# A change to a kernel

A Trainium2 kernel in Tile for eight cores. Each change is traced through the code before it is run; then its result is given, and at the end why.

## The inputs

From the reference program:

~~~python
D_MODEL = 1024
BATCH = 1
SEQ = 256
DEPTH = 1
D_MIX = D_MODEL
MOBA_HEADS = 8
MOBA_HEAD_DIM = 64
MOBA_WIDTH = MOBA_HEADS * MOBA_HEAD_DIM
MOBA_BLOCK = 256
MOBA_TOPK = 3
MOBA_QCHUNK = 128
ROPE_THETA = 500000.0
ROPE_DIM = MOBA_HEAD_DIM // 4
DN_HEADS = 4
DN_KEY_DIM = 128
DN_VAL_DIM = 128
DN_QK_WIDTH = DN_HEADS * DN_KEY_DIM
DN_WIDTH = DN_HEADS * DN_VAL_DIM
DN_CONV = 4
DN_CONV_CH = 2 * DN_QK_WIDTH + DN_WIDTH
DN_CHUNK = 64
IN_SPLITS = (MOBA_WIDTH, MOBA_WIDTH, MOBA_WIDTH, MOBA_WIDTH,
             DN_QK_WIDTH, DN_QK_WIDTH, DN_WIDTH, DN_WIDTH, DN_HEADS, DN_HEADS)
D_IN = sum(IN_SPLITS)
NORM_EPS = 1e-6
NEG_INF = -1e30
kernel_name = "hymba_moba_gated_deltanet_layer"
_drawn_inputs = setup_float32
def setup_float32(seed: int = 0) -> dict:
    key = jax.random.key(0)
    ks = jax.random.split(key, 12)
    f32 = jnp.float32
    nrm = lambda k_, shape: jax.random.normal(k_, shape, f32)
    x = nrm(ks[0], (BATCH, SEQ, D_MODEL))
    c = nrm(ks[1], (BATCH, D_MODEL))
    ada_w = nrm(ks[2], (DEPTH, D_MODEL, 3 * D_MODEL)) * (0.5 * D_MODEL ** -0.5)
    ada_b = 0.01 * nrm(ks[3], (DEPTH, 3 * D_MODEL))
    pre_norm_w = 1.0 + 0.02 * nrm(ks[4], (DEPTH, D_MODEL))
    post_norm_w = 1.0 + 0.02 * nrm(ks[5], (DEPTH, D_MODEL))
    w_in = nrm(ks[6], (DEPTH, D_MODEL, D_IN)) * D_MODEL ** -0.5
    conv_w = nrm(ks[7], (DEPTH, DN_CONV, DN_CONV_CH)) * DN_CONV ** -0.5
    a_log = jnp.log(jax.random.uniform(ks[8], (DEPTH, DN_HEADS), f32, 1.0, 16.0))
    dt = jnp.exp(jax.random.uniform(ks[9], (DEPTH, DN_HEADS), f32, math.log(0.001), math.log(0.1)))
    dt_bias = dt + jnp.log(-jnp.expm1(-dt))
    dn_norm_w = 1.0 + 0.02 * nrm(ks[10], (DEPTH, DN_VAL_DIM))
    w_out = nrm(ks[11], (DEPTH, D_MIX, D_MODEL)) * D_MIX ** -0.5
    return {"x": x, "c": c, "ada_w": ada_w, "ada_b": ada_b, "pre_norm_w": pre_norm_w,
            "post_norm_w": post_norm_w, "w_in": w_in, "conv_w": conv_w, "a_log": a_log,
            "dt_bias": dt_bias, "dn_norm_w": dn_norm_w, "w_out": w_out}
def setup_float32(seed=0):
    import zlib
    import numpy as np
    out = dict(_drawn_inputs(seed))
    spreads = {}
    factors = {'ada_b': 4.716, 'pre_norm_w': 6.122, 'post_norm_w': 22.603, 'dn_norm_w': 27.97}
    for name, (base, spread) in spreads.items():
        noise = np.random.default_rng([zlib.crc32(name.encode()), seed]).standard_normal(out[name].shape)
        drawn = base * np.exp(spread * noise) if base else spread * noise
        out[name] = __import__('jax').numpy.asarray(drawn.astype(out[name].dtype))
    for name, factor in factors.items():
        out[name] = (out[name] * factor).astype(out[name].dtype)
    return out
def setup_inputs():
    return {k: jnp.asarray(v).astype(jnp.bfloat16) for k, v in setup_float32(0).items()}
~~~

## The kernel

This version passes the check below.

~~~python
import numpy as np
import ml_dtypes
import concourse.bass as bass
from concourse import mybir
BF = mybir.dt.bfloat16
F32 = mybir.dt.float32
ACT = mybir.ActivationFunctionType
OP = mybir.AluOpType
AX = mybir.AxisListType
GROUPS = [list(range(8))]
NEG = -1e30
def input_shard_spec():
    eight = ("core_a", "core_b", "hbm")
    return {"c": (None, eight), "ada_w": (None, eight, None)}
def _consts():
    i = np.arange(128)
    r, c = i[:, None], i[None, :]
    ident = np.eye(128)
    upper = (r <= c).astype(np.float64)
    same = (r // 16) == (c // 16)
    bd = same.astype(np.float64)
    m_in = (same & (r > c)).astype(np.float64)
    m_int = (same & (r < c)).astype(np.float64)
    m_off = (~same & (r > c)).astype(np.float64)
    m_caus = np.where(r >= c, 0.0, NEG)
    i16 = ((i[:, None] % 16) == np.arange(16)[None, :]).astype(np.float64)
    perm = np.zeros((128, 128))
    for base in (0, 64):
        for a in range(8):
            perm[base + a + 8, base + a] = 1.0
            perm[base + a, base + a + 8] = 1.0
    blk = ((r % 32) == (c % 32)).astype(np.float64)
    t = np.arange(256, dtype=np.float64)
    inv = np.power(500000.0, -np.arange(0, 16, 2, dtype=np.float64) / 16.0)
    ang = t[None, :] * inv[:, None]
    cos = np.ones((128, 256))
    sin = np.zeros((128, 256))
    for base in (0, 64):
        cos[base : base + 8] = np.cos(ang)
        cos[base + 8 : base + 16] = np.cos(ang)
        sin[base : base + 8] = -np.sin(ang)
        sin[base + 8 : base + 16] = np.sin(ang)
    a = np.concatenate([upper, 1.0 - upper, -upper, m_in, m_int, m_off, bd, i16], axis=1)
    b = np.concatenate([m_caus, perm, blk, cos, sin], axis=1)
    f = lambda z: z.astype(ml_dtypes.bfloat16)
    return f(ident), f(a), f(b)
def kernel(tc, ins, outs):
    nc = tc.nc
    out = outs[0]
    ci, ca, cbm = _consts()
    ci_d = nc.inline_tensor(ci, name="ci")
    ca_d = nc.inline_tensor(ca, name="ca")
    cb_d = nc.inline_tensor(cbm, name="cbm")
    PE, DVE, SC, GP = nc.tensor, nc.vector, nc.scalar, nc.gpsimd
    ld = nc.sync.dma_start
    with tc.sbuf_pool(name="sb", bufs=1) as sb, tc.psum_pool(name="ps", bufs=1) as psp, tc.manual_schedule():
        bk = [psp.tile([128, 512], F32, name=f"bank{i}") for i in range(8)]
        def st(shape, dt=BF, name=None):
            return sb.tile(list(shape), dt, name=name)
        def mm(o, l, r, a=True, z=True, **kw):
            PE.matmul(o, lhsT=l, rhs=r, start=a, stop=z, **kw)
        wz = st([128, 512], name="wz")
        DVE.memset(wz[:], 0.0)
        def warm(b, n):
            for _ in range(n):
                mm(b[:], wz[:, 0:128], wz[:])
        def coll(out_t):
            h = tc.collective(replica_groups=GROUPS, shared_outs=[out_t], sems=1)
            return h, h.__enter__()
        ada = st([128, 3072], name="ada")
        ld(out=ada[:, 0:1024], in_=ins["ada_w"][0, :, 0:1024])
        c_sb = st([128, 1], name="c_sb")
        SC.dma_start(out=c_sb[:], in_=ins["c"][0, :].rearrange("(p o) -> p o", o=1))
        ld(out=ada[:, 1024:2048], in_=ins["ada_w"][0, :, 1024:2048])
        SC.preload_act_table_set("natural_log_exp_and_others")
        x_sb = st([128, 2, 1024], name="x_sb")
        xr = ins["x"][0, :, :].rearrange("(t p) d -> p t d", p=128)
        ld(out=x_sb[:, 0, :], in_=xr[:, 0, :])
        ld(out=x_sb[:, 1, :], in_=xr[:, 1, :])
        Ic = st([128, 128], name="Ic")
        ld(out=Ic[:], in_=ci_d[:, :])
        I = Ic[:]
        rows = st([44, 128], name="rows")
        ld(out=rows[12:36, :], in_=ins["ada_b"][0, :].rearrange("(m p) -> m p", p=128))
        ld(out=rows[36:44, :], in_=ins["pre_norm_w"][0, :].rearrange("(m p) -> m p", p=128))
        pid = nc.sync.partition_id()
        par = pid % 2
        hd = pid // 2
        h128 = hd * 128
        wr = ins["w_in"][0, :, :].rearrange("(c p) n -> p c n", p=128)
        wg = st([128, 8, 5], name="wg")
        A = st([128, 912], name="A")
        Bc = st([128, 896], name="Bc")
        w1 = st([128, 8, 384], name="w1")
        w2 = st([128, 8, 128], name="w2")
        w3 = st([128, 8, 192], name="w3")
        wo = st([128, 8, 1024], name="wo")
        xg = st([128, 256], name="xg")
        mhalf = st([128, 2], F32, name="mhalf")
        GP.memset(mhalf[:], -0.5)
        phalf = st([128, 2], F32, name="phalf")
        GP.memset(phalf[:], 0.5)
        epsx = st([128, 1], F32, name="epsx")
        GP.memset(epsx[:], 1e-6)
        one1 = st([128, 1], name="one1")
        GP.memset(one1[:], 1.0)
        ONE1 = one1[:]
        mq = st([128, 256], name="mq")
        mk = st([128, 256], name="mk")
        GP.memset(mq[64:128, :], 0.0)
        GP.memset(mk[64:128, :], 0.0)
        pad = st([128, 3, 259], name="pad")
        GP.memset(pad[:, :, 0:3], 0.0)
        mall = st([128, 8, 16], F32, name="mall")
        h1, cc1 = coll(mall[:])
        gpid = GP.partition_id()
        ghd = gpid // 2
        gh128 = ghd * 128
        dpar = DVE.partition_id() % 2
        cw3 = ins["conv_w"][0, :, :].rearrange("t (g n) -> t g n", g=3)
        GP.dma_start(out=rows[0:12, :], in_=cw3[:, :, bass.ds(gh128, 128)])
        adt = st([128, 2], name="adt")
        GP.dma_start(out=adt[:, 0:1], in_=ins["a_log"][:, bass.ds(ghd, 1)].to_broadcast([128, 1]))
        GP.dma_start(out=adt[:, 1:2], in_=ins["dt_bias"][:, bass.ds(ghd, 1)].to_broadcast([128, 1]))
        UPP, LOW, NUPP = A[:, 0:128], A[:, 128:256], A[:, 256:384]
        M_IN, M_INT, M_OFF, BD = A[:, 384:512], A[:, 512:640], A[:, 640:768], A[:, 768:896]
        I16 = A[:, 896:912]
        M_CAUS, PERM, BLK = Bc[:, 0:128], Bc[:, 128:256], Bc[:, 256:384]
        COS, SIN = Bc[:, 384:640], Bc[:, 640:896]
        ec = st([128, 1], F32, name="ec")
        SC.activation(ec[:], c_sb[:], ACT.Exp, scale=-1.0)
        DVE.tensor_scalar(ec[:], ec[:], 1.0, None, OP.add)
        DVE.reciprocal(ec[:], ec[:])
        scb = st([128, 1], name="scb")
        DVE.tensor_tensor(scb[:], ec[:], c_sb[:], OP.mult)
        pmod = bk[4]
        warm(bk[7], 7)
        for m in range(16):
            mm(pmod[:, m : m + 1], ada[:, 128 * m : 128 * m + 128], scb[:])
        mpart = st([128, 16], F32, name="mpart")
        hold = DVE.tensor_copy(mpart[:], pmod[:, 0:16])
        ssx = st([128, 2], F32, name="ssx")
        junk = st([128, 1024], F32, name="junk")
        junk2 = st([128, 1024], F32, name="junk2")
        rsx = st([128, 2], F32, name="rsx")
        lnx = st([128, 2], F32, name="lnx")
        dgx = st([128, 2, 128], name="dgx")
        def xln(t):
            SC.activation(lnx[:, t : t + 1], ssx[:, t : t + 1], ACT.Ln, scale=1.0 / 1024, bias=bx[:, t : t + 1])
            SC.activation(rsx[:, t : t + 1], lnx[:, t : t + 1], ACT.Exp, scale=-0.5)
        def xmm(t):
            for c in range(8):
                o = 256 * (c % 2) + 128 * t
                mm(bk[c // 2][:, o : o + 128], x_sb[:, t, 128 * c : 128 * c + 128], dgx[:, t, :])
        warm(bk[7], 6)
        inc = cc1.remote_dma_broadcast_einops(mall[:], mpart[:], remote_sem=cc1.sems[0], repeat="R p f -> S p R f")
        first = ld(out=wg[:], in_=wr[:, :, bass.ds(hd + 4096, 5)])
        tc.add_manual_dep(
            first.ins, hold.ins.name,
            mybir.DependencyInfo(mybir.DependencyClass.Sync, mybir.DependencyReason.DATA), reason="order",
        )
        ld(out=w1[:, 0:4, 0:128], in_=wr[:, 0:4, bass.ds(h128 + 2560, 128)])
        ld(out=w1[:, 4:8, 0:128], in_=wr[:, 4:8, bass.ds(h128 + 2560, 128)])
        ld(out=w1[:, :, 256:384], in_=wr[:, :, bass.ds(h128 + 3072, 128)])
        ld(out=A[:, 0:384], in_=ca_d[:, 0:384])
        ld(out=A[:, 384:912], in_=ca_d[:, 384:912])
        ld(out=w2[:, :, 0:64], in_=wr[:, :, bass.ds(pid * 64, 64)])
        ld(out=w2[:, :, 64:128], in_=wr[:, :, bass.ds(pid * 64 + 512, 64)])
        ld(out=Bc[:], in_=cb_d[:, :])
        ld(out=w1[:, :, 128:256], in_=wr[:, :, bass.ds(h128 + 2048, 128)])
        ld(out=w3[:, :, 0:64], in_=wr[:, :, bass.ds(pid * 64 + 1024, 64)])
        ld(out=w3[:, :, 64:128], in_=wr[:, :, bass.ds(pid * 64 + 1536, 64)])
        ld(out=w3[:, :, 128:192], in_=wr[:, :, bass.ds(pid * 64 + 3584, 64)])
        dnw = st([128, 1], name="dnw")
        ld(out=dnw[64:128, :], in_=ins["dn_norm_w"][0, bass.ds(par * 64, 64)].rearrange("(p o) -> p o", o=1))
        ld(out=ada[:, 2048:3072], in_=ins["ada_w"][0, :, 2048:3072])
        wsrc = ins["w_out"][0, :, :].rearrange("(s r p) n -> s p r n", s=2, p=64)
        ld(out=wo[0:64, :, :], in_=wsrc[0])
        for g in range(4):
            ld(out=xg[32 * g : 32 * g + 32, :], in_=ins["x"][0, bass.ds(pid * 32, 32), 256 * g : 256 * g + 256])
        pnw = st([128, 256], name="pnw")
        for g in range(4):
            ld(
                out=pnw[32 * g : 32 * g + 32, :],
                in_=ins["post_norm_w"][:, 256 * g : 256 * g + 256].to_broadcast([32, 256]),
            )
        cc1.wait_inc(cc1.sems[0], inc, acquire=[mall[:]])
        h1.__exit__(None, None, None)
        msum = st([128, 16], F32, name="msum")
        bx = st([128, 2], F32, name="bx")
        cut = [576, 560]
        rms = lambda t: SC.activation(
            junk[:, 0 : cut[t]], x_sb[:, t, 0 : cut[t]], ACT.Square, accum_out=ssx[:, t : t + 1]
        )
        def rms2(t):
            z = x_sb[:, t, cut[t] : 1024]
            DVE.scalar_tensor_tensor(
                junk2[:, cut[t] : 1024], z, 1.0, z, OP.mult, OP.mult, accum_out=bx[:, t : t + 1]
            )
            DVE.tensor_scalar(bx[:, t : t + 1], bx[:, t : t + 1], 1.0 / 1024, 1e-6, OP.mult, OP.add)
        rms(0)
        rms2(0)
        GP.tensor_scalar(rsx[:, 0:1], ssx[:, 0:1], 1.0 / 1024, bx[:, 0:1], OP.mult, OP.add)
        GP.tensor_tensor(rsx[:, 0:1], rsx[:, 0:1], mhalf[:, 0:1], OP.pow)
        rms(1)
        rms2(1)
        xln(1)
        DVE.tensor_scalar(dgx[:, 0, :], I, rsx[:, 0:1], None, OP.mult)
        prow = bk[4][:, 64:108]
        mm(prow, rows[:], I[0:44, 0:44])
        pc = st([128, 44], F32, name="pc")
        DVE.tensor_copy(pc[:], prow)
        DVE.tensor_reduce(msum[:], mall[:].rearrange("p r f -> p f r"), AX.X, OP.add)
        DVE.tensor_scalar(dgx[:, 1, :], I, rsx[:, 1:2], None, OP.mult)
        DVE.tensor_tensor(msum[:], msum[:], pc[:, 12:28], OP.add)
        xmm(0)
        xmm(1)
        DVE.scalar_tensor_tensor(msum[:, 8:16], msum[:, 8:16], 1.0, pc[:, 36:44], OP.add, OP.mult)
        ea = st([128, 1], F32, name="ea")
        SC.activation(ea[:], adt[:, 0:1], ACT.Exp)
        dtf = st([128, 1], F32, name="dtf")
        GP.tensor_copy(dtf[:], adt[:, 1:2])
        dgw = st([128, 12, 128], name="dgw")
        def tap(j):
            GP.tensor_scalar(dgw[:, j, :], I, pc[:, j : j + 1], None, OP.mult)
        for g3 in (1, 2):
            for t in range(4):
                tap(3 * t + g3)
        tap(0)
        tap(3)
        hT = st([128, 8, 256], name="hT")
        pg = bk[5]
        pk, pv, pq = bk[6][:, 0:256], bk[7][:, 0:256], bk[7][:, 256:512]
        order = [0, 2, 1, 3, 4, 6, 5, 7]
        for n, c in enumerate(order):
            src = bk[c // 2][:, 256 * (c % 2) : 256 * (c % 2) + 256]
            sc, sh = msum[:, 8 + c : 9 + c], msum[:, c : c + 1]
            if n % 2 == 0:
                DVE.tensor_scalar(hT[:, c, :], src, sc, sh, OP.mult, OP.add)
            else:
                SC.activation(hT[:, c, :], src, ACT.Identity, scale=sc, bias=sh)
            for t in range(2):
                mm(
                    pg[:, 8 * t : 8 * t + 5], hT[:, c, 128 * t : 128 * t + 128], wg[:, c, :],
                    n == 0 and t == 0, n == 7 and t == 1,
                )
            mm(pk, w1[:, c, 0:128], hT[:, c, :], n == 0, n == 7)
        def proj_f(p, w, lo, c0=0, c1=8):
            for c in range(c0, c1):
                mm(p, w[:, c, lo : lo + 128], hT[:, c, :], c == 0, c == 7)
        def conv(o, j, t0=0, t1=4):
            for t in range(t0, t1):
                mm(o, dgw[:, 3 * t + [2, 1, 0][j], :], pad[:, j, t : t + 256], t == 0, t == 3)
        ck, cv, cq = bk[4][:, 0:256], bk[6][:, 0:256], bk[7][:, 256:512]
        pgv = pg[:, 0:16].rearrange("p (t f) -> p t f", t=2)
        au = st([128, 2], F32, name="au")
        u = st([128, 2], F32, name="u")
        beta = st([128, 2], F32, name="beta")
        SC.activation(au[:], pgv[:, :, 4], ACT.Abs, bias=dtf[:])
        SC.activation(u[:], pgv[:, :, 4], ACT.Identity, bias=dtf[:])
        SC.activation(au[:], au[:], ACT.Exp, scale=-1.0)
        SC.activation(beta[:], pgv[:, :, 0], ACT.Exp, scale=-1.0)
        SC.activation(au[:], au[:], ACT.Ln, bias=1.0)
        SC.preload_act_table_set("exp_and_others")
        DVE.tensor_copy(pad[:, 1, 3:259], pk)
        proj_f(pv, w1, 256, 0, 4)
        conv(ck, 1)
        proj_f(pv, w1, 256, 4, 5)
        g = st([128, 2], F32, name="g")
        gh = st([128, 2], name="gh")
        gl = st([128, 2], name="gl")
        DVE.tensor_scalar(u[:], u[:], 0.0, ea[:], OP.max, OP.mult)
        DVE.scalar_tensor_tensor(g[:], au[:], ea[:], u[:], OP.mult, OP.add)
        DVE.scalar_tensor_tensor(gh[:], au[:], ea[:], u[:], OP.mult, OP.add)
        DVE.tensor_tensor(gl[:], g[:], gh[:], OP.subtract)
        DVE.tensor_scalar(beta[:], beta[:], 1.0, None, OP.add)
        DVE.reciprocal(beta[:], beta[:])
        wide = lambda z: z.to_broadcast([128, 128])
        pX = bk[1]
        for b in range(2):
            o = pX[:, 128 * b : 128 * b + 128]
            for i, gg in enumerate((gh, gl)):
                mm(o, wide(gg[:, b : b + 1]), UPP, i == 0, False)
                mm(o, NUPP, wide(gg[:, b : b + 1]), False, i == 1)
        proj_f(pv, w1, 256, 5, 8)
        pm = bk[5][:, 256:512]
        proj_f(pm, w2, 0, 0, 3)
        th = [st([128, 256], F32, name=f"th{j}") for j in range(3)]
        act = st([128, 3, 256], name="act")
        vT, kT, qT = act[:, 0, :], act[:, 1, :], act[:, 2, :]
        aX = st([128, 256], F32, name="aX")
        SC.activation(th[1][:], ck, ACT.Tanh, scale=0.5)
        SC.activation(aX[:], pX[:, 0:256], ACT.Abs)
        DVE.scalar_tensor_tensor(kT, th[1][:], 1.0, ck, OP.add, OP.mult)
        E = st([128, 2, 128], name="E")
        fl = lambda z: z.rearrange("p a b -> p (a b)")
        SC.activation(fl(E[:]), aX[:], ACT.Exp, scale=-1.0)
        SC.copy(pad[:, 0, 3:259], pv)
        pA = bk[2]
        k0, k1 = kT[:, 0:128], kT[:, 128:256]
        mm(pA[:, 0:128], k0, k0)
        mm(pA[:, 128:256], k1, k1)
        mm(pA[:, 256:384], k1, k0)
        ksq = st([128, 256], name="ksq")
        DVE.tensor_tensor(ksq[:], kT, kT, OP.mult)
        pS = bk[3][:, 64:66]
        for t in range(2):
            mm(pS[:, t : t + 1], ksq[:, 128 * t : 128 * t + 128], ONE1)
        pR, pT, pC = bk[0][:, 0:128], bk[0][:, 128:256], bk[0][:, 384:386]
        for i, gg in enumerate((gh, gl)):
            mm(pR, wide(gg[:, 0:1]), LOW, i == 0, i == 1)
        for i, gg in enumerate((gh, gl)):
            mm(pT, wide(gg[:, 1:2]), UPP, i == 0, i == 1)
        for i, gg in enumerate((gh, gl)):
            mm(pC[:, 0:1], UPP, gg[:, 1:2], i == 0, i == 1)
        for i, gg in enumerate((gh, gl)):
            mm(pC[:, 1:2], LOW, gg[:, 0:1], i == 0, i == 1)
        proj_f(pm, w2, 0, 3, 6)
        bc2 = lambda m: m.unsqueeze(1).to_broadcast([128, 2, 128])
        DIN = st([128, 2, 128], name="DIN")
        DOFF = st([128, 2, 128], name="DOFF")
        DVE.tensor_tensor(DIN[:], E[:], bc2(M_IN), OP.mult)
        sk = st([128, 2], F32, name="sk")
        K = st([128, 2, 128], name="K1")
        T = st([128, 2, 128], name="T1")
        ss = st([128, 2], F32, name="ss")
        pAd = pA[:, 0:256].rearrange("p (a b) -> p a b", a=2)
        DVE.tensor_scalar(sk[:], pS, 4e-6, None, OP.add)
        DVE.tensor_tensor(K[:], pAd, DIN[:], OP.mult)
        DVE.reciprocal(ss[:], sk[:])
        DVE.scalar_tensor_tensor(ss[:], ss[:], -1.0, beta[:], OP.mult, OP.mult)
        cb = st([128, 2], F32, name="cb")
        SC.activation(cb[:], pC, ACT.Copy, scale=-1.0)
        s_ = lambda b: ss[:, b : b + 1]
        sbc = ss[:].unsqueeze(2).to_broadcast([128, 2, 128])
        bT, bK, bR, bY = bk[1], bk[4], bk[3], bk[2]
        def scaled(T):
            DVE.tensor_tensor(T[:], bT[:, 0:256].rearrange("p (a b) -> p a b", a=2), sbc, OP.mult)
        for b in range(2):
            mm(bT[:, 128 * b : 128 * b + 128], K[:, b, :], I)
        scaled(T)
        DVE.tensor_tensor(DOFF[:], E[:], bc2(M_OFF), OP.mult)
        KO = st([128, 2, 128], name="KO")
        DVE.tensor_tensor(KO[:], pAd, DOFF[:], OP.mult)
        proj_f(pm, w2, 0, 6, 8)
        proj_f(pq, w1, 128, 0, 3)
        tap(6)
        tap(9)
        bs = st([128, 2], F32, name="bs")
        GP.tensor_scalar(bs[:], sk[:], 0.25, None, OP.mult)
        GP.tensor_tensor(bs[:], bs[:], phalf[:], OP.pow)
        DX = st([128, 256], name="DX")
        SC.activation(DX[:, 0:128], pR, ACT.Exp, scale=-1.0, bias=cb[:, 0:1])
        SC.activation(DX[:, 128:256], pT, ACT.Exp, scale=-1.0, bias=cb[:, 1:2])
        qk = st([128, 256], name="qk")
        SC.copy(qk[:], pm)
        qc = st([128, 256], name="qc")
        rt = st([128, 256], name="rt")
        qp = st([128, 256], name="qp")
        GP.tensor_tensor(qc[:], qk[:], COS, OP.mult)
        DTm = st([128, 3, 128], name="DTm")
        def tk_mm(T, K, wantT=True):
            if wantT:
                for b in range(2):
                    mm(bT[:, 128 * b : 128 * b + 128], K[:, b, :], T[:, b, :])
            for b in range(2):
                mm(bK[:, 128 * b : 128 * b + 128], T[:, b, :], K[:, b, :])
        def tk_ev(i):
            K = st([128, 2, 128], name=f"K{i}")
            T = st([128, 2, 128], name=f"T{i}")
            SC.copy(fl(K[:]), bK[:, 0:256])
            scaled(T)
            return T, K
        def rt_mm(K, RT):
            for b in range(2):
                mm(bR[:, 16 * b : 16 * b + 16], K[:, b, :], RT(b))
        def rt_ev(RT, nm):
            r = st([128, 2, 16], name=nm)
            for b in range(2):
                DVE.scalar_tensor_tensor(r[:, b, :], bR[:, 16 * b : 16 * b + 16], s_(b), RT(b), OP.mult, OP.add)
            return r
        ptm = bk[0][:, 0:384]
        def proj_t(t, c0=0, c1=8):
            for c in range(c0, c1):
                mm(ptm[:, 192 * t : 192 * t + 192], hT[:, c, 128 * t : 128 * t + 128], w3[:, c, :], c == 0, c == 7)
        tk_mm(T, K)
        rt_mm(K, lambda b: I16)
        conv(cv, 0, 0, 2)
        prm = bk[5][:, 0:256]
        mm(prm, PERM, qk[:])
        conv(cv, 0, 2, 4)
        T2, K2 = tk_ev(2)
        RT1 = rt_ev(lambda b: I16, "RT1")
        SC.copy(qp[:], prm)
        GP.tensor_tensor(rt[:], qp[:], SIN, OP.mult)
        SC.activation(th[0][:], cv, ACT.Tanh, scale=0.5)
        GP.tensor_tensor(mq[0:64, :], qc[0:64, :], rt[0:64, :], OP.add)
        GP.tensor_tensor(mk[0:64, :], qc[64:128, :], rt[64:128, :], OP.add)
        GP.tensor_tensor(DTm[:, 0::2, :], E[:], bc2(UPP), OP.mult)
        GP.tensor_copy(DTm[:, 1, :], DX[:, 128:256])
        dnc = st([128, 1], F32, name="dnc")
        GP.memset(dnc[0:64, :], 0.5)
        GP.tensor_scalar(dnc[64:128, :], dnw[64:128, :], -0.5 * 128**0.5, None, OP.mult)
        cf32 = st([128, 256], F32, name="cf32")
        GP.tensor_copy(cf32[:, 0:128], I)
        GP.tensor_copy(cf32[:, 128:256], BLK)
        IF, BLKF = cf32[:, 0:128], cf32[:, 128:256]
        tk_mm(T2, K2)
        rt_mm(K2, lambda b: RT1[:, b, :])
        proj_f(pq, w1, 128, 3, 7)
        T4, K4 = tk_ev(4)
        RT2 = rt_ev(lambda b: RT1[:, b, :], "RT2")
        DVE.scalar_tensor_tensor(vT, th[0][:], 1.0, cv, OP.add, OP.mult)
        tk_mm(T4, K4, False)
        rt_mm(K4, lambda b: RT2[:, b, :])
        proj_f(pq, w1, 128, 7, 8)
        proj_t(0, 0, 2)
        pV = bk[6][:, 0:256]
        for t in range(2):
            mm(pV[:, 128 * t : 128 * t + 128], vT[:, 128 * t : 128 * t + 128], I)
        K8 = st([128, 2, 128], name="K8")
        SC.copy(fl(K8[:]), bK[:, 0:256])
        RT4 = rt_ev(lambda b: RT2[:, b, :], "RT4")
        SC.copy(pad[:, 2, 3:259], pq)
        BKt = st([128, 3, 128], name="BKt")
        DVE.tensor_tensor(BKt[:, 2, :], pA[:, 256:384], DX[:, 0:128], OP.mult)
        rt_mm(K8, lambda b: RT4[:, b, :])
        gall = st([128, 8, 8], F32, name="gall")
        h2, cc2 = coll(gall[:])
        pgt = bk[2][:, 480:488]
        for m in range(8):
            mm(pgt[:, m : m + 1], ada[:, 2048 + 128 * m : 2048 + 128 * m + 128], scb[:])
        conv(cq, 2, 0, 2)
        sp = bk[5]
        for t in range(2):
            lo, n = 128 * t, 128 * (t + 1)
            mm(sp[:, lo : lo + n], mq[:, 128 * t : 128 * t + 128], mk[:, 0:n], True, False)
            mm(sp[:, lo + n - 128 : lo + n], I, M_CAUS, False, True)
        RT8 = rt_ev(lambda b: RT4[:, b, :], "RT8")
        MT = st([128, 2, 128], name="MT")
        for b in range(2):
            DVE.tensor_tensor(
                MT[:, b, :].rearrange("p (a j) -> p a j", j=16),
                RT8[:, b, :].unsqueeze(1).to_broadcast([128, 8, 16]),
                BD.rearrange("p (a j) -> p a j", j=16),
                OP.mult,
            )
        gpart = st([128, 8], F32, name="gpart")
        hold2 = DVE.tensor_copy(gpart[:], pgt)
        inc = cc2.remote_dma_broadcast_einops(gall[:], gpart[:], remote_sem=cc2.sems[0], repeat="R p f -> S p R f")
        first = ld(out=wo[64:128, :, :], in_=wsrc[1])
        tc.add_manual_dep(
            first.ins, hold2.ins.name,
            mybir.DependencyInfo(mybir.DependencyClass.Sync, mybir.DependencyReason.DATA), reason="order",
        )
        for t in range(2):
            SC.activation(BKt[:, t, :], pV[:, 128 * t : 128 * t + 128], ACT.Copy, scale=bs[:, t : t + 1])
        cc2.wait_inc(cc2.sems[0], inc, acquire=[gall[:]])
        h2.__exit__(None, None, None)
        oall = st([128, 8, 32], name="oall")
        h3, cc3 = coll(oall[:])
        def y_mm(T, Y, add, add1=False):
            if add1:
                mm(bY[:, 0:256], I, Y[:, 128:384], True, False)
            mm(bY[:, 0:256], T[:, 1, :], Y[:, 128:384], not add1, True)
            if add:
                mm(bR[:, 0:128], I, Y[:, 0:128], True, False)
            mm(bR[:, 0:128], T[:, 0, :], Y[:, 0:128], not add, True)
        def n_mm(l, r):
            for b in range(2):
                mm(bT[:, 128 * b : 128 * b + 128], l[:, b, :], r[:, b, :])
        def nk_mm(l, r):
            for b in range(2):
                mm(bK[:, 128 * b : 128 * b + 128], l[:, b, :], r[:, b, :])
        def ev(i, wantK, Yp=None, extra=lambda: None):
            NT = st([128, 2, 128], name=f"NT{i}")
            Y = st([128, 384], name=f"Y{i}")
            NK = None
            if wantK:
                NK = st([128, 2, 128], name=f"NK{i}")
                SC.copy(fl(NK[:]), bK[:, 0:256])
            scaled(NT)
            extra()
            if Yp is None:
                SC.copy(Y[:, 128:384], bY[:, 0:256])
            SC.copy(Y[:, 0:128], bR[:, 0:128])
            if Yp is not None:
                DVE.tensor_tensor(Y[:, 128:384], bY[:, 0:256], Yp[:, 128:384], OP.add)
            return NT, NK, Y
        P = st([128, 384], name="P")
        mx = st([128, 2], F32, name="mx")
        sm = st([128, 2], F32, name="sm")
        n_mm(KO, MT)
        nk_mm(MT, KO)
        y_mm(MT, fl(BKt[:]), False)
        conv(cq, 2, 2, 4)
        proj_t(0, 2, 4)
        NT, NK, Y = ev(1, True)
        DVE.tensor_reduce(mx[:, 0:1], sp[:, 0:128], AX.X, OP.max)
        DVE.tensor_reduce(mx[:, 1:2], sp[:, 128:384], AX.X, OP.max)
        n_mm(NK, NT)
        nk_mm(NT, NK)
        y_mm(NT, Y, True)
        proj_t(0, 4, 7)
        def between():
            DVE.tensor_scalar(mx[:], mx[:], -0.125, None, OP.mult)
            SC.activation(th[2][:], cq, ACT.Tanh, scale=0.5)
        NT2, NK2, Y2 = ev(2, True, Y, between)
        DVE.scalar_tensor_tensor(qT, th[2][:], 1.0, cq, OP.add, OP.mult)
        qsq = st([128, 256], name="qsq")
        GP.tensor_tensor(qsq[:], qT, qT, OP.mult)
        for t in range(2):
            lo, n = 128 * t, 128 * (t + 1)
            SC.activation(
                P[:, lo : lo + n], sp[:, lo : lo + n], ACT.Exp, bias=mx[:, t : t + 1], scale=0.125,
                accum_out=sm[:, t : t + 1],
            )
        n_mm(NK2, NT2)
        y_mm(NT2, Y2, True, True)
        pP = bk[7][:, 0:384]
        mm(pP[:, 0:256], k0, qT)
        mm(pP[:, 256:384], k1, qT[:, 128:256])
        proj_t(0, 7, 8)
        proj_t(1, 0, 2)
        NT4, _, Y4 = ev(3, False)
        PT = st([128, 384], name="PT")
        PmT = st([128, 384], name="PmT")
        DVE.tensor_tensor(PT[:], pP, fl(DTm[:]), OP.mult)
        pS2 = bk[5][:, 0:2]
        for t in range(2):
            mm(pS2[:, t : t + 1], qsq[:, 128 * t : 128 * t + 128], ONE1)
        pZ = bT[:, 0:128]
        mm(pZ, Y4[:, 256:384], I, True, False)
        mm(pZ, Y4[:, 256:384], NT4[:, 1, :], False, True)
        mm(bR[:, 0:128], I, Y4[:, 0:128], True, False)
        mm(bR[:, 0:128], NT4[:, 0, :], Y4[:, 0:128], False, True)
        mm(bY[:, 0:128], I, Y4[:, 128:256], True, False)
        mm(bY[:, 0:128], NT4[:, 1, :], Y4[:, 128:256], False, False)
        U1 = st([128, 128], name="U1")
        Z = st([128, 128], name="Z")
        SC.copy(Z[:], pZ)
        eo = st([128, 2], F32, name="eo")
        DVE.tensor_scalar(eo[:], pS2, 4e-6, 1.6384e-2, OP.add, OP.mult)
        DVE.tensor_scalar(U1[:], bR[:, 0:128], s_(0), None, OP.mult)
        DVE.reciprocal(sm[:], sm[:])
        gsum = st([128, 8], F32, name="gsum")
        pgb = bk[7]
        gv = gsum[:].rearrange("p (g u) -> p u g", u=2)
        grep = st([128, 2, 4, 32], F32, name="grep")
        DVE.tensor_reduce(gsum[:], gall[:].rearrange("p r f -> p f r"), AX.X, OP.add)
        DVE.tensor_tensor(gsum[:], gsum[:], pc[:, 28:36], OP.add)
        pPT = bk[6]
        for j in range(3):
            mm(pPT[:, 128 * j : 128 * j + 128], P[:, 128 * j : 128 * j + 128], I)
        proj_t(1, 2, 4)
        SC.copy(PmT[:], pPT[:, 0:384])
        ptv = ptm.rearrange("p (t f) -> p t f", t=2)
        bU = bY
        po = [bk[4], bk[3]]
        mm(bU[:, 0:128], Z[:], U1[:], False, True)
        mm(po[0][:, 0:128], PT[:, 0:128], U1[:])
        mm(po[1][:, 0:128], PT[:, 128:256], U1[:], True, False)
        proj_t(1, 4, 8)
        U2 = st([128, 128], name="U2")
        DVE.tensor_scalar(U2[:], bU[:, 0:128], s_(1), None, OP.mult)
        mm(po[1][:, 0:128], PT[:, 256:384], U2[:], False, True)
        og = st([128, 2, 128], name="og")
        jk = st([128, 128], F32, name="jk")
        gz = st([128, 2, 128], name="gz")
        mvs = st([128, 2, 64], name="mvs")
        thg = st([128, 2, 128], F32, name="thg")
        fo = [st([128, 1], F32, name=f"fo{t}") for t in range(2)]
        def square(t):
            SC.activation(jk[:], po[t][:, 0:128], ACT.Square, accum_out=fo[t][:])
            GP.tensor_tensor(fo[t][:], fo[t][:], eo[:, t : t + 1], OP.add)
            GP.tensor_tensor(fo[t][:], fo[t][:], mhalf[:, 0:1], OP.pow)
        pom = bk[6]
        def ogm(t):
            for j in range(t + 1):
                mm(
                    pom[:, 64 * t : 64 * t + 64], PmT[:, 128 * (t + j) : 128 * (t + j) + 128], mvs[:, j, :],
                    j == 0, j == t,
                )
        def ogm2(t):
            DVE.scalar_tensor_tensor(
                og[:, t, 0:64], pom[:, 64 * t : 64 * t + 64], sm[:, t : t + 1], gz[:, t, 0:64], OP.mult, OP.mult
            )
        def ogz(t):
            DVE.scalar_tensor_tensor(
                og[:, t, 64:128], po[t][:, bass.ds(dpar * 64, 64)], fo[t][:], gz[:, t, 64:128], OP.mult, OP.mult
            )
        square(0)
        SC.activation(thg[:], ptv[:, :, 64:192], ACT.Tanh, scale=0.5)
        square(1)
        SC.copy(mvs[:], ptv[:, :, 0:64])
        for uu in range(2):
            GP.tensor_copy(grep[:, uu, :, :], gv[:, uu, :].unsqueeze(2).to_broadcast([128, 4, 32]))
        ogm(0)
        ogm(1)
        warm(bk[1], 2)
        DVE.scalar_tensor_tensor(gz[:], thg[:], 1.0, ptv[:, :, 64:192], OP.add, OP.mult)
        ogm2(0)
        ogm2(1)
        ogz(0)
        ogz(1)
        pOT = [bk[2], bk[0]]
        payload = st([128, 8, 32], name="payload")
        for t in range(2):
            mm(pOT[t][:, 0:128], og[:, t, :], I)
        pay = payload[:].rearrange("p a b -> p (a b)")
        SC.activation(pay[:, 0:128], pOT[0][:, 0:128], ACT.Copy, scale=dnc[:])
        DVE.tensor_scalar(pay[:, 128:256], pOT[1][:, 0:128], dnc[:], None, OP.mult)
        SC.preload_act_table_set("natural_log_exp_and_others")
        for uu in range(2):
            mm(pgb[:, 128 * uu : 128 * uu + 128], grep[:, uu, :, :].rearrange("p a b -> p (a b)"), IF)
        warm(bk[1], 3)
        inc = cc3.remote_dma_broadcast_einops(oall[:], payload[:], remote_sem=cc3.sems[0], rearrange="R p S f -> S p R f")
        cc3.wait_inc(cc3.sems[0], inc, acquire=[oall[:]])
        h3.__exit__(None, None, None)
        fall = st([128, 8, 256], name="fall")
        h4 = tc.collective(replica_groups=GROUPS, shared_outs=[fall[:]], sems=4)
        cc4 = h4.__enter__()
        gp = st([128, 256], F32, name="gp")
        DVE.tensor_tensor(gp[:], pgb[:, 0:256], pnw[:], OP.mult)
        py = bk[4]
        for r in range(8):
            for g4 in range(4):
                mm(
                    py[32 * g4 : 32 * g4 + 32, 0:256], oall[:, r, :], wo[:, r, 256 * g4 : 256 * g4 + 256],
                    r == 0, r == 7, tile_position=(0, 32 * g4),
                )
        ysq = st([128, 1], F32, name="ysq")
        jy = st([128, 256], F32, name="jy")
        SC.activation(jy[:], py[:, 0:256], ACT.Square, accum_out=ysq[:])
        pys = bk[3]
        mm(pys[:, 0:1], BLKF, ysq[:])
        ry = st([128, 1], F32, name="ry")
        SC.activation(ry[:], pys[:, 0:1], ACT.Ln, scale=1.0 / 1024, bias=epsx[:])
        SC.activation(ry[:], ry[:], ACT.Exp, scale=-0.5)
        yg = st([128, 256], F32, name="yg")
        DVE.tensor_tensor(yg[:], py[:, 0:256], gp[:], OP.mult)
        fin = st([128, 256], name="fin")
        od = out[0, :, :].rearrange("(r t) n -> t r n", t=32)
        DVE.scalar_tensor_tensor(fin[:], yg[:], ry[:], xg[:], OP.mult, OP.add)
        quarters = [slice(32 * g, 32 * g + 32) for g in range(4)]
        incs = [
            cc4.remote_dma_broadcast_einops(fall[q], fin[q, :], remote_sem=cc4.sems[g], repeat="R p f -> S p R f")
            for g, q in enumerate(quarters)
        ]
        for g, q in enumerate(quarters):
            cc4.wait_inc(cc4.sems[g], incs[g], acquire=[fall[q]])
            nc.sync.dma_start(out=od[:, :, 256 * g : 256 * g + 256], in_=fall[q, :, :])
        h4.__exit__(None, None, None)
~~~

## The check

Each version is built for the chip and then run in the instruction-level simulator with its race detector on. The run must end, and the outputs must be finite and agree with the reference within bounds. A version can fail by a data race, a semaphore race, a deadlock, NaN or inf, wrong values, a read of memory that it has not written, or a refusal by the build. The simulator fills memory that was never written with NaN and refuses most reads of bytes that still belong to an earlier tile. Tile gives a tile its slot at its first write; tiles of one tag take their slots in the order in which the code first writes them, while other ready work may be reordered; a deadlock over slots is found when the kernel is built. The race detector takes semaphore waits and drains, with what follows from them, as order. Queue order serves between TensorE's matmuls and transposes, except in the row-tile case below; on another engine it does not order a compute instruction's write after an earlier compute instruction's read, whatever the distance. It also counts as data races, when nothing orders them, two engines on one PSUM bank and 32-partition quadrant, reads included; two matmuls from different row tiles of one tiling mode into one bank and quadrant; and two Pool instructions in which different Q7 cores both read or both write the same 16 partitions, the cores being counted from each operand's start partition. A wait on an engine's compute instruction covers its earlier compute instructions. Most reads of SBUF or PSUM bytes last written under another tensor's name are refused, padding included.

## Change 1, to the kernel above

~~~diff
--- before.py
+++ after.py
@@ -498,23 +498,17 @@
         NT, NK, Y = ev(1, True)
         DVE.tensor_reduce(mx[:, 0:1], sp[:, 0:128], AX.X, OP.max)
         DVE.tensor_reduce(mx[:, 1:2], sp[:, 128:384], AX.X, OP.max)
+        SC.activation(th[2][:], cq, ACT.Tanh, scale=0.5)
         n_mm(NK, NT)
         nk_mm(NT, NK)
         y_mm(NT, Y, True)
         proj_t(0, 4, 7)
         def between():
             DVE.tensor_scalar(mx[:], mx[:], -0.125, None, OP.mult)
-            SC.activation(th[2][:], cq, ACT.Tanh, scale=0.5)
         NT2, NK2, Y2 = ev(2, True, Y, between)
         DVE.scalar_tensor_tensor(qT, th[2][:], 1.0, cq, OP.add, OP.mult)
         qsq = st([128, 256], name="qsq")
         GP.tensor_tensor(qsq[:], qT, qT, OP.mult)
-        for t in range(2):
-            lo, n = 128 * t, 128 * (t + 1)
-            SC.activation(
-                P[:, lo : lo + n], sp[:, lo : lo + n], ACT.Exp, bias=mx[:, t : t + 1], scale=0.125,
-                accum_out=sm[:, t : t + 1],
-            )
         n_mm(NK2, NT2)
         y_mm(NT2, Y2, True, True)
         pP = bk[7][:, 0:384]
@@ -526,7 +520,7 @@
         PT = st([128, 384], name="PT")
         PmT = st([128, 384], name="PmT")
         DVE.tensor_tensor(PT[:], pP, fl(DTm[:]), OP.mult)
-        pS2 = bk[5][:, 0:2]
+        pS2 = bk[7][:, 480:482]
         for t in range(2):
             mm(pS2[:, t : t + 1], qsq[:, 128 * t : 128 * t + 128], ONE1)
         pZ = bT[:, 0:128]
@@ -539,6 +533,12 @@
         U1 = st([128, 128], name="U1")
         Z = st([128, 128], name="Z")
         SC.copy(Z[:], pZ)
+        for t in range(2):
+            lo, n = 128 * t, 128 * (t + 1)
+            SC.activation(
+                P[:, lo : lo + n], sp[:, lo : lo + n], ACT.Exp, bias=mx[:, t : t + 1], scale=0.125,
+                accum_out=sm[:, t : t + 1],
+            )
         eo = st([128, 2], F32, name="eo")
         DVE.tensor_scalar(eo[:], pS2, 4e-6, 1.6384e-2, OP.add, OP.mult)
         DVE.tensor_scalar(U1[:], bR[:, 0:128], s_(0), None, OP.mult)
@@ -549,18 +549,17 @@
         grep = st([128, 2, 4, 32], F32, name="grep")
         DVE.tensor_reduce(gsum[:], gall[:].rearrange("p r f -> p f r"), AX.X, OP.add)
         DVE.tensor_tensor(gsum[:], gsum[:], pc[:, 28:36], OP.add)
-        pPT = bk[6]
-        for j in range(3):
-            mm(pPT[:, 128 * j : 128 * j + 128], P[:, 128 * j : 128 * j + 128], I)
-        proj_t(1, 2, 4)
-        SC.copy(PmT[:], pPT[:, 0:384])
+        proj_t(1, 2, 5)
         ptv = ptm.rearrange("p (t f) -> p t f", t=2)
         bU = bY
         po = [bk[4], bk[3]]
         mm(bU[:, 0:128], Z[:], U1[:], False, True)
         mm(po[0][:, 0:128], PT[:, 0:128], U1[:])
         mm(po[1][:, 0:128], PT[:, 128:256], U1[:], True, False)
-        proj_t(1, 4, 8)
+        proj_t(1, 5, 8)
+        pPT = bk[6]
+        for j in range(3):
+            mm(pPT[:, 128 * j : 128 * j + 128], P[:, 128 * j : 128 * j + 128], I)
         U2 = st([128, 128], name="U2")
         DVE.tensor_scalar(U2[:], bU[:, 0:128], s_(1), None, OP.mult)
         mm(po[1][:, 0:128], PT[:, 256:384], U2[:], False, True)
@@ -593,6 +592,7 @@
         SC.activation(thg[:], ptv[:, :, 64:192], ACT.Tanh, scale=0.5)
         square(1)
         SC.copy(mvs[:], ptv[:, :, 0:64])
+        SC.copy(PmT[:], pPT[:, 0:384])
         for uu in range(2):
             GP.tensor_copy(grep[:, uu, :, :], gv[:, uu, :].unsqueeze(2).to_broadcast([128, 4, 32]))
         ogm(0)
~~~

### Trace

1. Hunks in order.
- Tanh of `cq` (bank 7, cols 256:512) into `th[2]` leaves `between()` and sits after the two `mx` reduces.
- Both softmax Exps (read `sp`, bank 5, cols 0:384; write `P`, `sm`) leave the spot after `qsq`.
- `pS2` goes from bank 5 cols 0:2 to bank 7 cols 480:482.
- The Exps return after `SC.copy(Z[:], pZ)`.
- `proj_t(1, 2, 4)`/`(1, 4, 8)` become `(1, 2, 5)`/`(1, 5, 8)`; the three `pPT` transposes (bank 6) follow the second.
- The `PmT` copy goes after the `mvs` copy.

2. Tanh. Is `cq` complete at the new place? `conv(cq, 2, 0, 2)` opens with start at t=0; `conv(cq, 2, 2, 4)` closes at t=3, issued before `proj_t(0, 2, 4)` and `ev(1, ...)`. Tanh follows that in code order, so Tile gives ACT a wait on the last conv matmul. PE work issued next goes to banks 1, 4, 2, 3, 0, none of them bank 7. `qT` on DVE reads `th[2]` and `cq` later, after Tanh. `between()` keeps one statement and still scales `mx`. This moves a reader earlier, but never ahead of its writer.

3. Exp. Do `sp` and `mx` survive until after `Z`? Bank 5 users after the scores: the two `mx` reduces, formerly `pS2`, and the Exps. With `pS2` gone, no printed line writes bank 5 between scores and Exp. Trip t=0 reads 0:128; t=1 has lo=128, n=256, reading 128:384. `mx` is scaled once by -0.125 inside `ev(2, ...)`, ahead of both Exps. `sm` is written by `accum_out`, and `DVE.reciprocal(sm[:], sm[:])` still follows in code, after `U1`. `P` is read only by the `pPT` matmuls, now further down. Had `pS2` stayed in bank 5, its write would have hit cols 0:2 of live scores; the shift to bank 7 removes that.

4. `pS2` at bank 7 cols 480:482. What lives there? These columns belong to `cq`, whose last reader is `qT`. `qsq` derives from `qT`, and `pS2` reads `qsq`, so the columns are dead. `pP` fills 0:384: 0:256 from k0, 256:384 from k1, both closed groups. A `pS2` matmul with start clears has_written bits, not data, over bank 7 (the Trainium skill's PSUM page), and nothing in bank 7 accumulates afterwards, so `pP` data stays.

5. Does PE write `pS2` while DVE reads `pP` for `PT`? Same bank and quadrants: on the chip that is a collision even at disjoint columns, per the same PSUM page. `PT` is written before `pS2` in code, and `pP` and `pS2` are slices of the one tile `bk[7]`; Tile serialises same-bank pairs of two engines within a tensor, so PE waits for `PT`. Cycle? `PT` needs `pP` and `DTm`, and DVE work ahead of it needs matmuls issued earlier. None depends on `pS2`. `eo` then reads 480:482 on DVE. The next bank 7 writer is `pgb`, much later, ordered behind `eo` by the same tracking.

6. `proj_t(1, ...)`. Channels: (0,2), (2,5), (5,8) give 0,1 | 2,3,4 | 5,6,7; start at c=0, stop at c=7, each once. Group 0 closed at `proj_t(0, 7, 8)`, before group 1 starts in bank 0, so no clear hits an open sum. The interleaved matmuls go to banks 2, 4, 3 and, after c=7, 6.

7. Bank 6. `pV` there was read by the `BKt` activations long before, so `pPT` may overwrite 0:384. The three slices of 128 cover exactly the read width. `pom` also is bank 6, cols 0:128, with a start. Can `ogm(0)` overwrite `pPT` before the copy? The `PmT` copy precedes `ogm(0)` in code and `ogm` reads `PmT`: both the data dependency and bank tracking hold PE back. First t=0 reads `PmT` 0:128; t=1 reads 128:256 and 256:384, all written.

8. Queue cycles. ACT order: `Z`, Exp, Exp, square(0), Tanh `thg`, square(1), `mvs`, `PmT`. `Z` waits for `pZ`, issued by PE before `pPT`. square(1) needs the last `po[1]` matmul, which needs `U2` from `bU`; PE reaches it after `pPT`, which needs only the Exps. `PmT` then unblocks `ogm`. The chain moves forward without a loop. Tanh and Exp both sit in `exp_and_others`, still preloaded here.

9. Weighing: the riskiest new access is `pS2` in bank 7 beside `pP`; it is closed by `PT` preceding it on the same tile and by `cq` being dead after `qT`. Bank 6 reuse closes through `PmT`. No fault was met, so the forecast is that the check is passed with unchanged values.

Verdict before the run: it passes the check (chance of passing: 94 in 100).

### Result

The version passed the check.

## Why change 1 passed

A near version produced NaN or inf:

~~~text
concourse.bass_interp.WorkerFailure: Worker process crashed during simulation: 1 (exit code 1), 2 (exit code 1), 3 (exit code 1), 5 (exit code 1), 6 (exit code 1), 8 (exit code 1)
Worker 1 raised bass_rust.NonfiniteError: dt.float32@bank5_107_set:[[512, 128], [1, 128]]_acted has 256 nonfinite elements, 1.5625%
(The other workers' errors are in this exception's `raised`, and on stderr.)
~~~

From that version to this one:

~~~diff
--- before.py
+++ after.py
@@ -521,5 +521,5 @@
         PmT = st([128, 384], name="PmT")
         DVE.tensor_tensor(PT[:], pP, fl(DTm[:]), OP.mult)
-        pS2 = bk[5][:, 0:2]
+        pS2 = bk[7][:, 480:482]
         for t in range(2):
             mm(pS2[:, t : t + 1], qsq[:, 128 * t : 128 * t + 128], ONE1)
~~~

The risky place is bank 5. Both softmax Exps now run after `SC.copy(Z[:], pZ)`, so the scores in `sp` must live past the `pS2` matmuls, which stand earlier in the code. `pS2 = bk[7][:, 480:482]` keeps them whole: between the scores and the Exps no printed line then writes bank 5. Columns 480:482 are free, because `qsq`, the operand of those matmuls, comes from `qT`, the last reader of `cq`; and `PT`, which reads `pP` in the same bank, precedes them in code, so Tile orders the pair.

The near version kept `pS2 = bk[5][:, 0:2]`. `mm` defaults to start, so its two one-column matmuls overwrote score columns 0 and 1 on 128 partitions with sums of squares. The first Exp then read `sp[:, 0:128]` with a bias taken from the true scores' maximum. The message fits exactly: a bank5 operand of 128 by 128 after the activation, with 256 nonfinite elements, which is 128 × 2 of 16384, or 1.5625%. Overflow of Exp on those sums is the likely mechanism; the message does not print the values. Tile kept the code's order, so this was no race but a live value overwritten.

On a chip. No chip run of this version is shown, and a pass in the simulator leaves that open.

The trace in hindsight. The forecast was right. Step 3 decided it, with `hit cols 0:2 of live scores`, and the near version's 256 elements confirm those two columns on 128 partitions. Steps 4 and 5 close the new home: `cq` is dead after `qT`, and `PT` comes before `pS2` on the same tile. Recounted: Exp ranges 0:128 and 128:384, channels 0,1 | 2,3,4 | 5,6,7, and the three 128-column slices of `pPT` all hold. One sentence of step 6 is false: its list of interleaved banks, 2, 4, 3 and 6, leaves out banks 7 and 1, since the `pS2` and `pZ` matmuls also stand between `proj_t(1, 0, 2)` and `proj_t(1, 2, 5)`. None of these is bank 0, so the step's conclusion holds. The pass settles, for the simulator, the doubts on bank 7 sharing, bank 6 reuse and queue cycles; no step rested on left-out lines.

To carry over. When a read of a PSUM bank is moved later, list every write to that bank between the old and the new place, including small results parked in its columns. Then check that any new columns given to such a result are dead by then, and that readers sharing their bank are ordered.
